# A change to a kernel

A Trainium2 kernel in raw Bass. Each change is traced through the code before it is run; then its result is given, and at the end why.

## The inputs

From the reference program:

~~~python
D_MODEL = 1024
BATCH = 1
SEQ = 2048
DEPTH = 1
DEC_BATCH = 8
DEC_SEQ = 4
PAST_LEN = 16384
PAGE_SIZE = 128
POOL_WIDTH = D_MODEL
POOL_WINDOWS = (2, 4, 8, 16)
N_POOL_GROUPS = len(POOL_WINDOWS)
POOL_GROUP_DIM = POOL_WIDTH // N_POOL_GROUPS
POOL_BUF = max(POOL_WINDOWS) - 1
RET_HEADS = 4
RET_QK_DIM = D_MODEL // RET_HEADS
RET_V_DIM = 2 * D_MODEL // RET_HEADS
RET_QK_WIDTH = RET_HEADS * RET_QK_DIM
RET_V_WIDTH = RET_HEADS * RET_V_DIM
RET_CHUNK = 128
ROPE_BASE = 10000.0
EPS = 1e-6
IN_WIDTHS = (POOL_WIDTH, POOL_WIDTH, RET_QK_WIDTH, RET_QK_WIDTH, RET_V_WIDTH, RET_V_WIDTH, 2 * D_MODEL)
IN_WIDTH = sum(IN_WIDTHS)
IN_SPLITS = tuple(int(s) for s in np.cumsum(IN_WIDTHS)[:-1])
kernel_name = "pool_retention_gated_hybrid_step"
_drawn_inputs = setup_inputs
def setup_inputs(seed: int = 0) -> dict:
    key = jax.random.key(seed)
    ks = jax.random.split(key, 16)
    f32 = jnp.float32
    nrm = jax.random.normal
    return {
        "x_prompt": nrm(ks[0], (BATCH, SEQ, D_MODEL), f32),
        "x_sample": nrm(ks[1], (DEC_BATCH, DEC_SEQ, D_MODEL), f32),
        "state_pool": nrm(ks[2], (DEPTH, DEC_BATCH, POOL_BUF, POOL_WIDTH), f32),
        "state_ret": 0.1 * nrm(ks[3], (DEPTH, DEC_BATCH, RET_HEADS, RET_QK_DIM, RET_V_DIM), f32),
        "g_norm": 1.0 + 0.02 * nrm(ks[4], (DEPTH, D_MODEL), f32),
        "w_in": nrm(ks[5], (DEPTH, D_MODEL, IN_WIDTH), f32) * D_MODEL ** -0.5,
        "b_gate": 0.02 * nrm(ks[6], (DEPTH, 2 * D_MODEL), f32),
        "w_pool_group": nrm(ks[7], (DEPTH, N_POOL_GROUPS, POOL_GROUP_DIM, POOL_GROUP_DIM), f32) * POOL_GROUP_DIM ** -0.5,
        "pool_scale": 1.0 + 0.02 * nrm(ks[8], (DEPTH, POOL_WIDTH), f32),
        "gn_ret": 1.0 + 0.02 * nrm(ks[9], (DEPTH, RET_V_WIDTH), f32),
        "w_branch_pool": nrm(ks[10], (DEPTH, POOL_WIDTH, D_MODEL), f32) * POOL_WIDTH ** -0.5,
        "w_branch_ret": nrm(ks[11], (DEPTH, RET_V_WIDTH, D_MODEL), f32) * RET_V_WIDTH ** -0.5,
        "w_out": nrm(ks[12], (DEPTH, D_MODEL, D_MODEL), f32) * D_MODEL ** -0.5,
        "g_final": 1.0 + 0.02 * nrm(ks[13], (D_MODEL,), f32),
    }
def setup_inputs(seed=0):
    import zlib
    import numpy as np
    out = dict(_drawn_inputs(seed))
    spreads = {}
    factors = {'b_gate': 8.0, 'pool_scale': 8.0, 'gn_ret': 8.0, 'g_final': 2.744}
    for name, (base, spread) in spreads.items():
        noise = np.random.default_rng([zlib.crc32(name.encode()), seed]).standard_normal(out[name].shape)
        drawn = base * np.exp(spread * noise) if base else spread * noise
        out[name] = __import__('jax').numpy.asarray(drawn.astype(out[name].dtype))
    for name, factor in factors.items():
        out[name] = (out[name] * factor).astype(out[name].dtype)
    return out
~~~

## The kernel

This version passes the check below. Parts that the changes do not touch are left out, as marked.

~~~python
from contextlib import ExitStack
import numpy as np
import concourse.bass as bass
from concourse import mybir
F32 = mybir.dt.float32
F32R = mybir.dt.float32r
ALU = mybir.AluOpType
ACT = mybir.ActivationFunctionType
P = 128
D = 1024
SEQ = 2048
T = 512
NB = SEQ // T
NT = T // P
KT = D // P
HEADS = 4
DK = 256
DV = 512
CHUNK = 256
NC = T // CHUNK
GROUPS = 4
WINDOWS = (2, 4, 8, 16)
GW = D // GROUPS
HIST = max(WINDOWS) - 1
SB = 8
ST = 4
S = SB * ST
# ... lines 28 to 31 left out
NS = 2
KH = KT // 2
PROD = 7
A11B11, A12B21, S2T2, S1T1, S3T3, S4B22, A22T4 = range(PROD)
# ... lines 36 to 49 left out
NJ = len(FIRST)
ALL = NS * NJ
# ... lines 52 to 54 left out
def kind(j):
    return JOBS[j][0]
# ... lines 57 to 60 left out
    return sum(kind(i) in kinds for i in range(j))
# ... lines 62 to 73 left out
LAST_UNITS |= {first + KT - 1: (name, 4 * p + 4) for name, pair in (("bp", (BP0, BP1)), ("out", (OUT0, OUT1)))
               for p, first in enumerate(pair)}
SROWS = 96
SCOLS = 3 * P
# ... lines 78 to 83 stand in the diff
    inv = (np.float32(10000.0) ** (-np.arange(0, DK, 2, dtype=np.float32) / np.float32(DK))).astype(np.float32)
    def angles(pos):
# ... lines 86 to 91 left out
    rope = np.zeros((HEADS, 2, NS, P, 2, 2 * T), np.float32)
    for h in range(HEADS):
        for i, scale in enumerate((g[h] ** (local + 1.0), g[h] ** -(local + 1.0) * DK ** -0.5)):
# ... lines 95 to 115 left out
    return {
        "c_rope": rope, "c_mask": mask, "c_count": count.reshape(P, -1),
        "c_ident": np.eye(P, dtype=np.float32),
        "c_sample_cos": two(dcos), "c_sample_sin": two(dsin),
        "c_sample": sample, "c_sample_decay": sample_decay, "c_sample_mask": sample_mask, "c_sample_row": row,
# ... lines 121 to 134 stand in the diff
        place = [16512]
        def at(name, shape, dt=F32):
# ... lines 137 to 150 left out
        base = place[0]
# ... lines 152 to 175 left out
        sm_out = at("sm_out", [SROWS, SCOLS])
# ... lines 177 to 226 left out
        stats = at("stats", [P, NT, 6])
        mean_var = at("mean_var", [P, NT, 2])
        var_eps = at("var_eps", [P, NT])
# ... lines 230 to 241 left out
        og = at("og", [P, NT, DV])
# ... lines 243 to 272 left out
        s_p = [at(f"s_p{i}", [P, 4, 2, SCOLS]) for i in range(2)]
        s_pt = at("s_pt", [S, 6, 2, SCOLS])
# ... lines 275 to 286 left out
        s_c = at("s_c", [P, HEADS, 3])
# ... lines 288 to 299 left out
        s_v = at("s_v", [P, DV], F32R)
        s_v_whole = at("s_v_whole", [S, DV])
        s_norm = at("s_norm", [S, DV])
        s_og = at("s_og", [S, DV])
# ... lines 304 to 308 left out
        s_u = at("s_u", [S, D])
        s_z = at("s_z", [S, D])
        hist_rows = at("hist_rows", [16, D])
        banks = [ctx.enter_context(nc.psum_tensor(f"bank{i}", [P, 512], F32)) for i in range(8)]
# ... lines 313 to 323 left out
        def sem(name):
            return ctx.enter_context(nc.semaphore(name))
        ident_in, consts_in, norm_b_in, fills = (
# ... lines 327 to 333 left out
        w_summed, wa_hi_done, wa_lo_done, product = (
# ... lines 335 to 337 left out
        sx_ready, sm_mm, sm_copied, sm_stored = sem("sx_ready"), sem("sm_mm"), sem("sm_copied"), sem("sm_stored")
# ... lines 339 to 341 left out
        z_sig, z_mul, g_sig = sem("z_sig"), sem("z_mul"), sem("g_sig")
# ... lines 343 to 353 left out
        o_mm, bn_done, var_ready, o_pow, bias_ready, normed = (
            sem("o_mm"), sem("bn_done"), sem("var_ready"), sem("o_pow"), sem("bias_ready"), sem("normed"))
# ... lines 356 to 366 left out
        hist_mm, hist_copied = sem("hist_mm"), sem("hist_copied")
        s_consts_in, s_late_in, s_rest_out = sem("s_consts_in"), sem("s_late_in"), sem("s_rest_out")
        s_state_in = [sem(f"s_state_in{i}") for i in range(SB)]
        s_state_out = [sem(f"s_state_out{i}") for i in range(4)]
        s_w_in = [sem(f"s_w_in{i}") for i in range(SRING)]
        s_p_in = [sem(f"s_p_in{i}") for i in range(2)]
        s_pt_in = sem("s_pt_in")
# ... lines 374 to 397 stand in the diff
        block = ctx.enter_context(nc.Block())
        def x_place(n):
# ... lines 400 to 404 left out
        def x_operand(n, i):
            buf, sums, _last = x_place(n)
# ... lines 407 to 453 left out
        def turn_scale(j):
# ... lines 455 to 460 stand in the diff
            if n >= TURNED:
# ... lines 462 to 484 left out
        def _(sp):
# ... lines 486 to 515 left out
            def weights(j):
                if j >= 2:
                    sp.wait_ge(wa_lo_done, PROD * (j - 2) + S4B22 + 1)
# ... lines 519 to 522 left out
            def rope_tables(j):
# ... lines 524 to 528 left out
                sp.dma_start(tabs[:], io["c_rope"][h, "qk".index(what), sb]).then_inc(tabs_in, 16)
            def sample_tokens():
                sp.wait_ge(x_turned, PROD * NS * PAIRS)
                sp.dma_start(sm_x[:], io["x_sample"].rearrange("q t d -> (q t) d")).then_inc(xs_in[0], 16)
# ... lines 533 to 539 stand in the diff
                if what in ("k", "v"):
                    for q in range(4):
# ... lines 542 to 546 left out
                for t in range(2):
# ... lines 548 to 554 left out
                    elif what == "z":
                        sp.wait_ge(z_mul, 2 * before(j, "z", "zp") + t + 1)
                        sp.dma_start(z_d[b, i, part], out).then_inc(c_stored[j % 2], 16)
# ... lines 558 to 563 left out
                    elif what == "gate":
                        sp.wait_ge(g_sig, 3 * before(j, "gate") + 3)
# ... lines 566 to 605 left out
            done = PROD * (ALL - 1)
# ... lines 607 to 753 left out
            for out, src in ((s_c[:], io["c_sample"][0:HEADS].rearrange("h p n -> p h n")),
# ... lines 755 to 759 left out
                sp.dma_start(out, src, allow_slow_non_contiguous=True).then_inc(s_consts_in, 16)
            def job(h, i):
# ... lines 762 to 776 stand in the diff
                    sp.dma_start(s_pt[:, i], src).then_inc(s_pt_in, 16)
            def load_states(h):
                for q in seqs:
                    if h:
                        sp.wait_ge(s_act.sem, s_act.done("head", h - 1, f"scaled{q}"))
                    src = io["state_ret"][0, q, h].rearrange("(k p) v -> p k v", p=P)
                    sp.dma_start(s_in[:, q], src).then_inc(s_state_in[q], 16)
            def load_pair(n):
                if n >= SRING:
                    sp.wait_ge(s_w_used, n - SRING + 1)
# ... lines 787 to 794 left out
                sp.dma_start(s_w[:, n % SRING, :, 0:src.shape[-1]], src.rearrange("(k p) c -> p k c", p=P))\
                    .then_inc(s_w_in[n % SRING], 16)
            load_parts(0)
            load_states(0)
            for out, src in ((s_final_g[:], io["g_final"].rearrange("(o d) -> o d", o=1).broadcast_to([S, D])),
                             (s_gate_b[:].rearrange("p g c -> p (g c)"), io["b_gate"].broadcast_to([S, 2 * D])),
                             (s_pool_s[:], io["pool_scale"].broadcast_to([S, D])),
                             (s_x[:], io["x_sample"].rearrange("q t d -> (q t) d"))):
                sp.dma_start(out, src, allow_slow_non_contiguous=True).then_inc(s_late_in, 16)
# ... lines 804 to 816 stand in the diff
        @block.gpsimd
        def _(pool):
            pool.memset(half[:], -0.5).then_inc(fills, 1)
            pool.memset(history[:], 0.0).then_inc(fills, 1)
            pool.wait_ge(fills, 1)
# ... lines 822 to 825 left out
            def x_sums(n):
                buf, sums, _last = x_place(n)
# ... lines 828 to 833 left out
            def weight_sums(j, steps):
# ... lines 835 to 841 left out
                if 1 in steps:
                    pool.wait_ge(w_summed, 4 * j + 1)
                    if j:
                        pool.wait_ge(wa_lo_done, PROD * (j - 1) + A22T4 + 1)
# ... lines 846 to 883 left out
            for b in range(NB):
                for h in range(HEADS):
                    hb = b * HEADS + h
                    for c in range(NC):
                        pool.wait_ge(var_ready, 2 * hb + c + 1)
                        w = slice(2 * c, 2 * c + 2)
                        pool.tensor_tensor(inv_std[:, w], var_eps[:, w], half[:, 0:2], ALU.pow).then_inc(o_pow, 1)
# ... lines 891 to 893 left out
            pool.sem_inc(s_pow.sem, 1)
            def inverse_std(part, h, name):
                pool.wait_ge(s_dve.sem, s_dve.done(part, h, name))
                pool.tensor_tensor(s_small[:, 1:2], s_small[:, 0:1], half[0:S, 0:1], ALU.pow).then_inc(s_pow.sem, 1)
            pool.wait_ge(s_consts_in, 16 * 7)
            pool.memset(s_ext[:, :, :, 0:1], 0.0).then_inc(fills, 1)
            pool.memset(s_y[:], 0.0).then_inc(fills, 1)
            pool.memset(s_qm[:], 0.0).then_inc(fills, 1)
            for h in range(HEADS):
                part = s_pt
# ... lines 904 to 911 stand in the diff
                for q in seqs:
                    if q == 5:
                        inverse_std("head", h, "var_eps")
                    pool.wait_ge(s_act.sem, s_act.done("head", h, f"scaled{q}"))
                    pool.dma_start(io["ret_sample"][0, q, h].rearrange("(k p) v -> p k v", p=P), s_out[:, q % 4])\
                        .then_inc(s_state_out[q % 4], 16)
            for k in range(4):
                pool.wait_ge(s_state_out[k], HEADS * (16 * SB // 4))
            pool.wait_ge(s_act.sem, s_act.done("head", HEADS - 1, "u"))
# ... lines 921 to 924 left out
            pool.wait_ge(s_dve.sem, s_dve.done("tail", 0, "final"))
            pool.dma_start(io["y_sample"].rearrange("q t d -> (q t) d"), s_x[:]).then_inc(s_rest_out, 16)
            pool.wait_ge(s_rest_out, 16 * (SB + 2))
# ... lines 928 to 930 left out
        def _(pe):
# ... lines 932 to 942 left out
            def one_product(j, i):
                n = PROD * j + i
                bank = banks[3 * (j % 2) + (0, 1, 0, 2, 0, 2, 0)[i]]
                first = i in (A11B11, A12B21, S1T1)
# ... lines 947 to 964 left out
                for k in range(KH):
                    mm = split_product(bank[:], wa_hi[:, s, k, :], wa_lo[:, s, k, :], xa_hi[:, i, k, :],
                                       xa_lo[:, i, k, :], first and k == 0, k == KH - 1, not first)
                if j >= NJ and i in (A11B11, A12B21, S1T1, S4B22):
                    mm = sample(j, i, s)
                mm.then_inc(product, 1)
            def sample(j, i, s):
# ... lines 972 to 982 stand in the diff
                    mm = pe.matmul(out, x, wa_lo[:, s, k, :], start=False, stop=k == KH - 1, skip_group_check=True)
# ... lines 984 to 1038 left out
            def scores(hb):
# ... lines 1040 to 1054 left out
            def update(hb, c):
# ... lines 1056 to 1067 left out
            def output(hb, c):
                s, b, h = hb % 2, hb // HEADS, hb % HEADS
                cross = c or b
                first = out_bank(hb, c)
# ... lines 1072 to 1116 left out
            def group(b, g):
# ... lines 1118 to 1120 left out
                if g == 0:
                    pe.wait_ge(normed, 4 * (b + 1) * HEADS)
# ... lines 1123 to 1140 left out
            def project(b, p, kts):
                outs = ((0, 1, 6, 7), (2, 3, 4, 5))[p]
                pe.wait_ge(m_gated, KT * b + 4 * p + 4)
                for kt in kts:
# ... lines 1145 to 1147 left out
                    for i, out in enumerate(outs):
                        w = slice(i * P, (i + 1) * P)
                        mm = split_product(banks[out][:, :], m_hi[:, kt, w], m_lo[:, kt, w], w_hi[:, u % RING, :],
                                           w_lo[:, u % RING, :], kt == 0, kt == KT - 1)
                        if kt == KT - 1:
                            mm.then_inc(out_mm, 1)
# ... lines 1154 to 1160 stand in the diff
            for b in range(NB):
                for h in range(HEADS):
                    hb = b * HEADS + h
                    update(hb, 0)
# ... lines 1165 to 1190 left out
            pe.sem_inc(s_mm.sem, s_mm.credit)
            def wait(part, h, name, steps=s_dve):
                pe.wait_ge(steps.sem, steps.done(part, h, name))
# ... lines 1194 to 1199 left out
            def unit(n, k, bank, lhs, first, last, at_col=0, width=512):
                if k % 2 == 0:
                    pe.wait_ge(s_w_in[n % SRING], 16 * (n // SRING + 1))
# ... lines 1203 to 1207 left out
                for k in range(KT):
                    unit(n0 + k // 2, k, bank, lhs[:, k, :], k == 0, k == KT - 1)
# ... lines 1210 to 1217 stand in the diff
                    mm = pe.matmul(banks[0][0:S, 0:S], s_qkt[:, 2 + a, :], s_qkt[:, a, :], start=a == 0, stop=a == 1)
                mm.then_inc(s_mm.sem, 1)
# ... lines 1220 to 1222 left out
                if kt % 4 == 3:
                    mm.then_inc(hist_mm, 1)
# ... lines 1225 to 1235 stand in the diff
                    for a in range(2):
                        mm = pe.matmul(banks[((4, 5), (7, 0))[q % 2][a]][:, :], s_km[:, q, a * P:(a + 1) * P], s_v[:],
                                       start=True, stop=True)
                    mm.then_inc(s_mm.sem, 1)
                for q in seqs:
                    pe.wait_ge(s_state_in[q], h * 16 + 16)
                    for a in range(2):
                        mm = pe.matmul(banks[1][0:S, :], s_qm[:, a, q * S:(q + 1) * S], s_in[:, q, a, :],
                                       start=False, stop=q == SB - 1 and a == 1)
                    if q == SB - 1:
                        mm.then_inc(s_mm.sem, 1)
                    if q:
                        update(q - 1)
# ... lines 1249 to 1256 stand in the diff
            transposes(6, s_u[:], KT).then_inc(s_mm.sem, 1)
            wait("tail", 0, f"pooled{GROUPS - 1}")
            for g in range(GROUPS):
                for k in range(2):
                    unit(SMIX + g, k, (1, 7)[g // 2], s_pool[:, 2 * g + k].rearrange("p q t -> p (q t)"),
                         k == 0, k == 1, (g % 2) * GW, GW)
            wait("tail", 0, "gated1")
            transposes(0, s_mix[:], KT).then_inc(s_mm.sem, 1)
            wait("tail", 0, "pg_t", s_act)
            panel(SBP, 4, s_pgt)
            panel(SBP + 4, 5, s_pgt)
            wait("tail", 0, "m_added1")
            transposes(6, s_g[:, 0:2].rearrange("p g c -> p (g c)"), KT).then_inc(s_mm.sem, 1)
            wait("tail", 0, "m_t", s_act)
# ... lines 1271 to 1273 left out
        def _(act):
            def squares(n):
                _buf, sums, last = x_place(n)
# ... lines 1277 to 1285 left out
            def x_high(n, i):
                act.wait_ge(x_turned, PROD * n + i + 1)
                act.activation(xa_hi[:, i, :, n * P:(n + 1) * P], banks[1 + i][:].rearrange("p (k t) -> p k t", k=KH),
                               ACT.Copy).then_inc(x_hi_done, 1)
# ... lines 1290 to 1346 left out
            def gate(j, t, e):
# ... lines 1348 to 1351 left out
            def z_sigmoid(j, t):
# ... lines 1353 to 1358 left out
                act.activation(tmp[t][:], c_out[:, j % 2, t], ACT.Sigmoid).then_inc(z_sig, 1)
            def turn_high(j, q):
                n = 4 * before(j, "k", "v") + q
                turned_free(act, n)
                act.wait_ge(turn_mm, n + 1)
                act.activation(turned[:, n % TURNED, 0].rearrange("p i d -> p (i d)"), banks[turn_bank(j, q)][:], ACT.Copy,
                               scale=turn_scale(j)).then_inc(turn_hi, 1)
            def rope_high(j, t):
                act.wait_ge(rope_done, 2 * before(j, "q", "k") + t + 1)
                act.activation(qk_high[t][:], c_out[:, j % 2, t], ACT.Copy).then_inc(qk_hi_done, 1)
            def sample_tokens(i):
# ... lines 1370 to 1372 left out
                if i == 3:
                    act.wait_ge(x_pow, NS * PAIRS + 1)
                    act.activation(sm_n[:], sm_x[:], ACT.Copy, scale=x_inv[0:S, 0:1]).then_inc(x_normed, 1)
                if i == 6:
# ... lines 1377 to 1379 left out
                    for k in (0, 2):
                        act.activation(sx[:, :, k * S:(k + 1) * S], sm_t[:], ACT.Copy).then_inc(x_copied, 1)
# ... lines 1382 to 1388 left out
                    if n == PAIRS - 1 and i < SLOTS:
                        weight_high(i)
# ... lines 1391 to 1402 stand in the diff
                    if kind(j) == "gate":
                        if i == S2T2:
                            gate(j, 0, 0)
                        if i == S4B22:
# ... lines 1407 to 1418 left out
                    if j == NJ - 1:
# ... lines 1420 to 1433 stand in the diff
                act.wait_ge(raw_in[u % RAW], 16 * (u // RAW + 1))
                if u >= RING:
# ... lines 1436 to 1438 left out
                act.activation(w_hi[:, u % RING, 0:width], raw[:, u % RAW, 0:width], ACT.Copy).then_inc(w_hi_done, 1)
# ... lines 1440 to 1442 left out
            def state_high(hb, c):
# ... lines 1444 to 1452 left out
                act.activation(st_hi[:], state[:, hb % HEADS], ACT.Copy).then_inc(st_hi_done, 1)
            def scores_high(hb, c):
                act.wait_ge(sc_masked, 2 * hb + c + 1)
                act.activation(sc_hi[:, c, :], sc[:, c, :], ACT.Copy).then_inc(sc_hi_done, 1)
            def normalize(hb, c):
# ... lines 1458 to 1460 left out
                for t in range(2):
                    i = 2 * c + t
                    act.activation(og[:, i, :], banks[out_bank(hb, c) + t][:], ACT.Identity, scale=inv_std[:, i:i + 1],
                                   bias=norm_bias[:, i:i + 1]).then_inc(normed, 1)
# ... lines 1465 to 1545 left out
            act.sem_inc(s_act.sem, s_act.credit)
            def do(out, in_, func=ACT.Copy, **k):
                act.activation(out, in_, func, **k).then_inc(s_act.sem, 1)
            def wait(part, h, name, steps=s_dve):
                act.wait_ge(steps.sem, steps.done(part, h, name))
            def used(n):
                act.wait_ge(s_w_used, n)
            def scaled(h, q):
                wait("head", h, f"new{q}_1")
                n = SB * h + q
# ... lines 1556 to 1563 stand in the diff
                do(s_qkt[:].rearrange("p s t -> p (s t)"), banks[7][:, 0:4 * S])
# ... lines 1565 to 1584 stand in the diff
            wait("tail", 0, "pg_t", s_mm)
            do(s_pgt[:].rearrange("p k t -> p (k t)"), banks[0][:, 0:KT * S])
            wait("tail", 0, "m_t", s_mm)
            do(s_mt[:].rearrange("p k t -> p (k t)"), banks[6][:, 0:KT * S])
            wait("tail", 0, "x1")
            do(s_sq[:], s_x[:], ACT.Square, accum_out=s_small[:, 2:3])
        @block.vector
        def _(dve):
            def tt(out, a, b_, op, s):
                return dve.tensor_tensor(out, a, b_, op).then_inc(s, 1)
            def x_variance(n):
# ... lines 1596 to 1599 left out
                dve.tensor_scalar(x_var[:, w], x_sum[:, w], 1.0 / D, EPS, ALU.mult, ALU.add).then_inc(x_var_ready, 1)
# ... lines 1601 to 1608 left out
            def x_sums(n):
                buf, sums, _last = x_place(n)
# ... lines 1611 to 1653 left out
            def rope(j, t, steps):
# ... lines 1655 to 1674 left out
            def windows(j, t):
# ... lines 1676 to 1704 left out
                first = sb == 0 and t == 0
# ... lines 1706 to 1713 left out
            def turn_low(j, q):
                n = 4 * before(j, "k", "v") + q
                turned_free(dve, n)
                dve.wait_ge(turn_hi, n + 1)
                dve.scalar_tensor_tensor(out=turned[:, n % TURNED, 1].rearrange("p i d -> p (i d)"),
                                         in0=banks[turn_bank(j, q)][:], scalar=turn_scale(j),
                                         in1=turned[:, n % TURNED, 0].rearrange("p i d -> p (i d)").bitcast(F32),
                                         op0=ALU.mult, op1=ALU.subtract).then_inc(turn_lo, 1)
# ... lines 1722 to 1753 left out
            for j in range(ALL):
                for i in range(PROD):
                    evict(j, i)
                    weight_low(PROD * j + i + SLOTS)
                    if j and kind(j - 1) in ("q", "k") and i < 2:
# ... lines 1759 to 1766 stand in the diff
                    if kind(j) in ("q", "k") and i >= S4B22:
                        rope(j, 0, (i - S4B22,))
                    if i == S4B22 and kind(j) == "u":
# ... lines 1770 to 1880 left out
            def merge(b, p):
                for c in range(5):
                    d = 4 * p + c
                    if c < 4:
                        dve.wait_ge(bp_mm, KT * b + d + 1)
                        dve.wait_ge(sg_arrived[d // 2], 16 * (2 * b + 2))
                        part = sg[:, d // 2, d % 2, :]
# ... lines 1888 to 1906 left out
            def final(b):
# ... lines 1908 to 1994 left out
            dve.sem_inc(s_dve.sem, s_dve.credit)
            def st(out, a, b_, op):
                dve.tensor_tensor(out, a, b_, op).then_inc(s_dve.sem, 1)
            def stt(out, in0, scalar, in1, op0, op1):
                dve.scalar_tensor_tensor(out=out, in0=in0, scalar=scalar, in1=in1, op0=op0, op1=op1)\
                    .then_inc(s_dve.sem, 1)
            def wait(part, h, name, steps=s_dve):
                dve.wait_ge(steps.sem, steps.done(part, h, name))
            dve.wait_ge(s_consts_in, 16 * 7)
            dve.wait_ge(fills, 3)
            wait("once", 0, "hist", s_mm)
            for k in range(2):
                for_hist = banks[5 + k][:, 0:4 * SB * HIST].rearrange("p (k q r) -> p k q r", k=4, q=SB)
                dve.tensor_copy(s_ext[:, 4 * k:4 * k + 4, :, 1:16], for_hist).then_inc(s_dve.sem, 1)
            for k in range(2):
                dve.wait_ge(hist_mm, k + 1)
                dve.tensor_copy(hist_rows[:, k * 512:(k + 1) * 512], banks[2 + k][0:16, :]).then_inc(hist_copied, 1)
# ... lines 2012 to 2037 stand in the diff
                    st(s_k[w, :], k[w, :], s_k[w, :].bitcast(F32), ALU.subtract)
                wait("head", h, "k_low1")
                for q in seqs:
                    dve.tensor_scalar(s_km[:, q, :], s_k[:].bitcast(F32),
                                      s_row[:, q:q + 1], None, ALU.mult).then_inc(s_dve.sem, 1)
                wait("head", h, "qk_t", s_act)
                own = s_qm[:].rearrange("p a (q r) -> p a q r", r=S + ST)[:, :, :, 0:ST]
                dve.tensor_copy(own, s_qkt[:, 0:2, :].rearrange("p a (q t) -> p a q t", t=ST)).then_inc(s_dve.sem, 1)
                wait("head", h, "scores", s_mm)
# ... lines 2047 to 2054 stand in the diff
                        st(s_in[:, q, a, :], banks[((4, 5), (7, 0))[q % 2][a]][:], s_in[:, q, a, :], ALU.add)
                for q in range(6):
                    add_update(q)
                wait("head", h, "o", s_mm)
                dve.bn_stats(s_small[:, 8:14], banks[1][0:S, :]).then_inc(s_dve.sem, 1)
                wait("head", h, "stats")
                dve.bn_aggr(s_small[:, 6:8], s_small[:, 8:14]).then_inc(s_dve.sem, 1)
                wait("head", h, "mean_var")
# ... lines 2063 to 2068 stand in the diff
                stt(s_small[:, 4:5], s_small[:, 6:7], -1.0, s_small[:, 3:4], ALU.mult, ALU.mult)
                for q in (6, 7):
                    add_update(q)
                wait("head", h, "z_sig", s_act)
                rest = s_pt
                og = s_og[:].rearrange("p (j c) -> p j c", j=2)
                st(og, rest[:, 0:2, 0, P:], og, ALU.mult)
# ... lines 2076 to 2084 stand in the diff
                if h == 0:
                    dve.wait_ge(s_late_in, 16 * 4)
                g = s_g[:, h, :].rearrange("p (j c) -> p j c", j=2)
                st(g, rest[:, 4:6, 0, P:], s_gate_b[:, h, :].rearrange("p (j c) -> p j c", j=2), ALU.add)
                for p in range(2):
                    w = slice(p * 512, (p + 1) * 512)
                    used(4 * h + 2 * p + 2)
                    if p == 0 and h:
                        wait("head", h - 1, "y1")
                    st(s_y[:, w], banks[2 + p][0:S, :], s_y[:, w], ALU.add)
            wait("tail", 0, "u_t", s_mm)
            dve.tensor_copy(s_ext[:, :, :, 16:20], banks[6][:, 0:KT * S].rearrange("p (k q t) -> p k q t", k=KT, t=ST))\
                .then_inc(s_dve.sem, 1)
            src, dst, valid = s_ext, s_wa, 0
            for g in range(GROUPS):
                wait("tail", 0, f"window{g - 1}" if g else "u_t")
# ... lines 2101 to 2104 left out
            for g in range(GROUPS):
                k = slice(2 * g, 2 * g + 2)
                wait("tail", 0, f"window{GROUPS - 1}")
                stt(s_pool[:, k], (s_wa, s_wb)[g % 2][:, k, :, 16:20], 1.0 / WINDOWS[g], s_ext[:, k, :, 16:20],
                    ALU.mult, ALU.subtract)
            for p in range(2):
                w = slice(p * 512, (p + 1) * 512)
                wait("tail", 0, f"gate{2 + p}", s_act)
                wait("tail", 0, None)
# ... lines 2114 to 2157 left out
~~~

## The check

Each version is built for the chip and then run in the instruction-level simulator with its race detector on. The run must end, and the outputs must be finite and agree with the reference within bounds. A version can fail by a data race, a semaphore race, a deadlock, NaN or inf, wrong values, a read of memory that it has not written, or a refusal by the build. The simulator fills memory that was never written with NaN and refuses most reads of bytes that still belong to an earlier tile.

## Change 1, to the kernel above

~~~diff
--- before.py
+++ after.py
@@ -78,6 +78,11 @@
 SRING = 6
 SQ, SV0, SK, SV1, SZP, SU, SZ0, SZ1 = range(8)
 SMIX, SBP, SOUT, SPAIRS = 16, 20, 28, 36
+MM_FRONT = ["qk_t", "scores"]
+ACT_FRONT = ["k_high", "qk_t", "v_whole", "v_high"]
+DVE_SUMS = ["p_sum0", "p_sum1"]
+DVE_ROPE = [f"rope{k}" for k in range(6)]
+DVE_FRONT = ["k_low0", "k_low1"] + [f"km{q}" for q in range(SB)] + ["qm", "masked", "v_low"]
 def gammas():
     return 1.0 - 2.0 ** (-5.0 - np.arange(HEADS, dtype=np.float64))
 def shape_constants():
@@ -121,14 +126,19 @@
     }
 class Steps:
     credit = 1
-    def __init__(self, sem, once, head, tail):
-        self.sem, self.names = sem, {"once": once, "head": head, "tail": tail}
+    def __init__(self, sem, once, head, tail, front=()):
+        self.sem, self.names, self.front = sem, {"once": once, "head": head, "tail": tail}, front
         self.length = {k: len(v) for k, v in self.names.items()}
     def done(self, part, h, name):
+        if part == "head" and name in self.front:
+            part, h = ("head", h - 1) if h else ("once", 0)
+        names = self.names[part]
+        if part == "head" and h == HEADS - 1:
+            names = [n for n in names if n not in self.front]
         base = 1 + (0 if part == "once" else self.length["once"])
         if part == "tail":
-            base += HEADS * self.length["head"]
-        k = self.names[part].index(name) + 1 if name else 0
+            base += HEADS * self.length["head"] - len(self.front)
+        k = names.index(name) + 1 if name else 0
         return h * self.length["head"] + (base + k) if part == "head" else base + k
 def build(nc, io):
     with ExitStack() as ctx:
@@ -374,24 +384,22 @@
         s_w_used, s_pt_sum = sem("s_w_used"), sem("s_pt_sum")
         seqs = range(SB)
         s_pow = Steps(sem("s_pow"), [], ["o"], ["out"])
-        s_mm = Steps(sem("s_mm"), ["hist"],
-                     ["qk_t", "scores"] + [f"update{q}" for q in range(6)] + ["o", "update6", "update7", "og_t"],
-                     ["u_t", "pg_t", "m_t"])
-        s_act = Steps(sem("s_act"), [],
-                      ["k_high", "qk_t", "v_whole", "v_high"] + [f"scaled{q}" for q in range(5)]
-                      + ["normed"] + [f"scaled{q}" for q in range(5, SB)] + ["z_sig", "u", "zp_sig"],
-                      ["gate0", "gate1", "gate2", "gate3", "pg_t", "m_t", "squared"])
-        s_dve = Steps(sem("s_dve"), ["hist0", "hist1"],
-                      ["p_sum0", "p_sum1"] + [f"rope{k}" for k in range(6)] + ["k_low0", "k_low1"]
-                      + [f"km{q}" for q in seqs]
-                      + ["qm", "masked", "v_low"] + [f"new{q}_{a}" for q in range(6) for a in range(2)]
-                      + ["stats", "mean_var", "var", "var_eps", "scale", "bias"]
+        s_mm = Steps(sem("s_mm"), ["hist"] + MM_FRONT,
+                     [f"update{q}" for q in range(6)] + ["o", "update6", "update7", "og_t"] + MM_FRONT,
+                     ["u_t", "pg_t", "m_t"], MM_FRONT)
+        s_act = Steps(sem("s_act"), ACT_FRONT,
+                      [f"scaled{q}" for q in range(5)] + ["z_sig", "u", "zp_sig", "normed"]
+                      + [f"scaled{q}" for q in range(5, SB)] + ACT_FRONT,
+                      ["gate0", "gate1", "gate2", "gate3", "pg_t", "m_t", "squared"], ACT_FRONT)
+        s_dve = Steps(sem("s_dve"), ["hist0", "hist1"] + DVE_SUMS + DVE_ROPE + DVE_FRONT,
+                      [f"new{q}_{a}" for q in range(6) for a in range(2)]
+                      + ["stats", "mean_var", "var", "var_eps"] + DVE_SUMS + ["scale", "bias"]
                       + [f"new{q}_{a}" for q in (6, 7) for a in range(2)]
-                      + ["z_silu", "og", "og_t", "zp_silu", "gate", "y0", "y1"],
+                      + ["z_silu", "og"] + DVE_ROPE + ["og_t"] + DVE_FRONT + ["zp_silu", "gate", "y0", "y1"],
                       ["u_t"] + [f"window{k}" for k in range(GROUPS)] + [f"pooled{g}" for g in range(GROUPS)]
                       + ["gate_y0", "gate_y1",
                          "mixed0", "mixed1", "gated0", "gated1", "m_gated0", "m_added0", "m_gated1", "m_added1",
-                         "x0", "x1", "var", "final"])
+                         "x0", "x1", "var", "final"], DVE_SUMS + DVE_ROPE + DVE_FRONT)
         w_in = io["w_in"][0]
         gamma = gammas()
         last_h = NB * HEADS
@@ -455,6 +463,8 @@
             return float(gamma[JOBS[j][1]] ** CHUNK) if kind(j) == "k" else 1.0
         def turn_bank(j, q):
             return 6 + q % 2 if j < NJ else 7
+        def turn_slot(j):
+            return 2 if j <= NJ else 1
         def turned_free(engine, n):
             if n >= 4 * before(NJ, "k", "v"):
                 new_operands(engine, NJ)
@@ -533,7 +543,7 @@
                 sp.dma_start(sm_g[:], io["g_norm"][0].rearrange("(k p) -> p k", p=P),
                              allow_slow_non_contiguous=True).then_inc(xs_in[0], 16)
             def store_sample(j):
-                sp.wait_ge(sm_copied, 2 * (j - NJ) + 2)
+                sp.wait_ge(sm_copied, j - NJ + 1)
                 sp.dma_start(sp_d[j - NJ], sm_out[:]).then_inc(sm_stored, 16)
             def store(j):
                 what, i, part = JOBS[j]
@@ -762,15 +772,15 @@
                 return sp_d[2 * HEADS - 1 + 8 * h + i][0:2 * S].rearrange("(r t) c -> t r c", r=2)
             def load_parts(h):
                 if h >= 2:
-                    sp.wait_ge(s_dve.sem, s_dve.done("head", h - 1, None))
-                    sp.wait_ge(s_act.sem, s_act.done("head", h - 1, None))
+                    sp.wait_ge(s_dve.sem, s_dve.done("head", h - 2, "v_low"))
+                    sp.wait_ge(s_act.sem, s_act.done("head", h - 2, "v_high"))
                 for i, part in enumerate((SQ, SK, SV0, SV1)):
                     for c in range(COPIES):
                         sp.dma_start(s_p[h % 2][c * S:(c + 1) * S, i], job(h, part)).then_inc(s_p_in[h % 2], 16)
             def load_rest(h):
                 if h:
                     sp.wait_ge(s_dve.sem, s_dve.done("head", h - 1, "gate"))
-                    sp.wait_ge(s_act.sem, s_act.done("head", h, None))
+                    sp.wait_ge(s_act.sem, s_act.done("head", h - 1, "zp_sig"))
                 gates = [sp_d[g if g < 2 * HEADS - 1 else NJ - 1][0:2 * S].rearrange("(r t) c -> t r c", r=2)
                          for g in (2 * h, 2 * h + 1)]
                 for i, src in enumerate((job(h, SZ0), job(h, SZ1), job(h, SZP), job(h, SU), *gates)):
@@ -804,13 +814,15 @@
             sp.dma_start(io["pool_sample"][0][:, 0:HIST - ST, :], io["state_pool"][0][:, ST:HIST, :])\
                 .then_inc(state_stored, 16)
             load_rest(0)
-            for n in range(4):
+            for n in range(SRING):
                 load_pair(n)
+            load_parts(1)
             for h in range(1, HEADS):
-                load_parts(h)
                 load_states(h)
+                if h + 1 < HEADS:
+                    load_parts(h + 1)
                 load_rest(h)
-                for n in range(4 * h, 4 * h + 4):
+                for n in range(4 * h + SRING - 4, min(4 * h + SRING, SMIX)):
                     load_pair(n)
             for n in range(SMIX, SPAIRS):
                 load_pair(n)
@@ -904,8 +916,9 @@
                 pool.wait_ge(s_pt_in, 16 * 6 * (h + 1))
                 pool.tensor_tensor(part[:, :, 0], part[:, :, 0], part[:, :, 1], ALU.add).then_inc(s_pt_sum, 1)
                 pool.wait_ge(s_pt_sum, 2 * h + 1)
-                pool.tensor_tensor(part[:, :, 0, 2 * P:], part[:, :, 0, 2 * P:], part[:, :, 0, 0:P], ALU.add)\
-                    .then_inc(s_pt_sum, 1)
+                both = part[:, :, 0, P:].rearrange("p n (j c) -> p n j c", j=2)
+                first = part[:, :, 0, 0:P].rearrange("p n (j c) -> p n j c", j=1).broadcast_to([S, 6, 2, P])
+                pool.tensor_tensor(both, both, first, ALU.add).then_inc(s_pt_sum, 1)
                 if h == 0:
                     pool.wait_ge(hist_copied, 2)
                     pool.dma_start(io["pool_prompt"][0, 0], hist_rows[1:16, :]).then_inc(s_rest_out, 16)
@@ -972,11 +985,9 @@
                 n = j - NJ
                 if i == A11B11:
                     pe.wait_ge(sx_ready, 1)
-                    if n:
-                        pe.wait_ge(sm_copied, 2 * n)
-                if i == A12B21:
-                    pe.wait_ge(sm_copied, 2 * n + 1)
-                out = banks[6][0:SROWS, 0:P] if i in (A11B11, A12B21) else banks[6][0:SROWS, P:2 * P]
+                    pe.wait_ge(sm_copied, n)
+                c = {A11B11: 0, A12B21: 1}.get(i, 2)
+                out = banks[6][0:SROWS, c * P:(c + 1) * P]
                 for k in range(KH):
                     x = sx[:, k + (0 if i in (A11B11, S1T1) else KH), :]
                     pe.matmul(out, x, wa_hi[:, s, k, :], start=i == A11B11 and k == 0, stop=False, skip_group_check=True)
@@ -1154,7 +1165,7 @@
                     if kt < KT - 1:
                         mm.then_inc(unit_used, 1)
             pe.wait_ge(turn_lo, 4 * before(ALL, "k", "v"))
-            pe.wait_ge(sm_copied, 2 * NJ)
+            pe.wait_ge(sm_copied, NJ)
             scores(0)
             for done in (c11_done, c12_done, c21_done, c22_done):
                 pe.wait_ge(done, ALL)
@@ -1210,8 +1221,9 @@
             pe.wait_ge(out_squared, KT * NB)
             pe.wait_ge(s_consts_in, 16 * 7)
             def front(h):
-                pe.wait_ge(fills, 5)
                 wait("head", h, "rope5")
+                if h:
+                    wait("head", h - 1, "new7_1")
                 transposes(7, s_qk[0:S].rearrange("p s a f -> p (s a f)"), 4).then_inc(s_mm.sem, 1)
                 wait("head", h, "qk_t", s_act)
                 for a in range(2):
@@ -1225,11 +1237,14 @@
             for k in range(2):
                 mm = transposes(5 + k, s_old[:, k * 512:(k + 1) * 512], 4)
             mm.then_inc(s_mm.sem, 1)
-            wait("once", 0, "hist1")
+            pe.wait_ge(hist_copied, 2)
+            front(0)
+            pe.wait_ge(fills, 5)
             for h in range(HEADS):
-                front(h)
-                wait("head", h, "masked")
+                wait("head", h, "v_low")
                 wait("head", h, "v_whole", s_act)
+                if h:
+                    wait("head", h - 1, "normed", s_act)
                 pe.matmul(banks[1][0:S, :], s_sc[:], s_v_whole[:], start=True, stop=False)
                 def update(q):
                     wait("head", h, f"new{q - 2}_1" if q >= 2 else "v_low")
@@ -1249,8 +1264,12 @@
                 update(SB - 1)
                 wait("head", h, "og")
                 transposes(6, s_og[:], 4).then_inc(s_mm.sem, 1)
+                if h + 1 < HEADS:
+                    front(h + 1)
                 wait("head", h, "og_t")
                 for p in range(2):
+                    if h:
+                        wait("head", h - 1, f"y{p}")
                     for v in range(4):
                         unit(4 * h + 2 * p + v // 2, v, 2 + p, s_ogt[:, v, :], v == 0, v == 3)
             wait("head", HEADS - 1, "u", s_act)
@@ -1391,12 +1410,18 @@
             act.wait_ge(consts_in, 16 * 4)
             for j in range(ALL):
                 for i in range(PROD):
+                    if j >= NJ and i == A22T4:
+                        act.wait_ge(product, PROD * j + S4B22 + 1)
+                        if j > NJ:
+                            act.wait_ge(sm_stored, 16 * (j - NJ))
+                        act.activation(sm_out[:], banks[6][0:SROWS, 0:SCOLS], ACT.Copy).then_inc(sm_copied, 1)
                     evict(j, i)
                     weight_high(PROD * j + i + SLOTS)
                     if i == 0 and j and kind(j - 1) in ("z", "zp"):
                         z_sigmoid(j - 1, 1)
-                    if j and kind(j - 1) in ("k", "v") and 2 <= i < 6:
-                        turn_high(j - 1, i - 2)
+                    q = i - turn_slot(j)
+                    if j and kind(j - 1) in ("k", "v") and 0 <= q < 4:
+                        turn_high(j - 1, q)
                     for t in range(2):
                         if i == 2 * t and j and kind(j - 1) in ("q", "k"):
                             rope_high(j - 1, t)
@@ -1420,14 +1445,6 @@
                         x_new_high(i)
                     if j == NJ - 2:
                         sample_tokens(i)
-                    if j >= NJ and i == A11B11:
-                        act.wait_ge(product, PROD * j + A11B11 + 1)
-                        if j > NJ:
-                            act.wait_ge(sm_stored, 16 * (j - NJ))
-                        act.activation(sm_out[:, 0:P], banks[6][0:SROWS, 0:P], ACT.Copy).then_inc(sm_copied, 1)
-                    if j >= NJ and i == A22T4:
-                        act.wait_ge(product, PROD * j + S4B22 + 1)
-                        act.activation(sm_out[:, P:], banks[6][0:SROWS, 0:2 * P], ACT.Copy).then_inc(sm_copied, 1)
             def high(u):
                 if u >= NB * UB:
                     return
@@ -1556,8 +1573,7 @@
                 if n >= 4:
                     act.wait_ge(s_state_out[q % 4], 16 * (n // 4))
                 do(s_out[:, q % 4], s_in[:, q], scale=s_decay[:, h:h + 1])
-            act.wait_ge(s_consts_in, 16 * 7)
-            for h in range(HEADS):
+            def front(h):
                 wait("head", h, "rope5")
                 do(s_k[:], s_qk[:, 1].rearrange("p a f -> p (a f)"))
                 wait("head", h, "qk_t", s_mm)
@@ -1565,20 +1581,25 @@
                 v = s_p[h % 2][:, 2:4, 0, P:]
                 do(s_v_whole[:].rearrange("p (j c) -> p j c", j=2), v[0:S], scale=s_c[0:S, h, 0:1])
                 do(s_v[:].rearrange("p (j c) -> p j c", j=2), v, scale=s_c[:, h, 0:1])
+            act.wait_ge(s_consts_in, 16 * 7)
+            front(0)
+            for h in range(HEADS):
                 for q in range(5):
                     scaled(h, q)
+                act.wait_ge(s_pt_sum, 2 * h + 2)
+                part = s_pt
+                if h:
+                    wait("head", h - 1, "og_t", s_mm)
+                do(s_og[:].rearrange("p (j c) -> p j c", j=2), part[:, 0:2, 0, P:], ACT.Sigmoid)
+                w = slice(h * GW, (h + 1) * GW)
+                do(s_u[:, w], part[:, 3, 0, P:])
+                do(s_z[:, w], part[:, 2, 0, P:], ACT.Sigmoid)
                 wait("head", h, "bias")
                 do(s_norm[:], banks[1][0:S, :], ACT.Identity, scale=s_small[:, 3:4], bias=s_small[:, 4:5])
                 for q in range(5, SB):
                     scaled(h, q)
-                act.wait_ge(s_pt_sum, 2 * h + 2)
-                part = s_pt
-                if h:
-                    wait("head", h - 1, "og")
-                do(s_og[:].rearrange("p (j c) -> p j c", j=2), part[:, 0:2, 0, P:], ACT.Sigmoid)
-                w = slice(h * GW, (h + 1) * GW)
-                do(s_u[:, w], part[:, 3, 0, P:])
-                do(s_z[:, w], part[:, 2, 0, P:], ACT.Sigmoid)
+                if h + 1 < HEADS:
+                    front(h + 1)
             for k in range(4):
                 wait("head", HEADS - 1, "gate")
                 do(s_g[:, k, :], s_g[:, k, :], ACT.Sigmoid)
@@ -1759,8 +1780,9 @@
                         rope(j - 1, 1, (i,))
                     if i == A11B11 and j and kind(j - 1) == "u":
                         windows(j - 1, 1)
-                    if j and kind(j - 1) in ("k", "v") and 2 <= i < 6:
-                        turn_low(j - 1, i - 2)
+                    q = i - turn_slot(j)
+                    if j and kind(j - 1) in ("k", "v") and 0 <= q < 4:
+                        turn_low(j - 1, q)
                     for t in range(2):
                         if j and (kind(j - 1), i) in (("q", 2 + 2 * t), ("k", 3 + 2 * t)):
                             rope_low(j - 1, t)
@@ -2012,26 +2034,30 @@
             dve.wait_ge(fills, 5)
             def used(n):
                 dve.wait_ge(s_w_used, n)
-            for h in range(HEADS):
+            def sums(h):
                 part = s_p[h % 2]
                 dve.wait_ge(s_p_in[h % 2], 16 * 4 * COPIES * (h // 2 + 1))
-                if h == 0:
-                    dve.wait_ge(s_consts_in, 16 * 7)
-                else:
-                    wait("head", h - 1, "qk_t", s_mm)
-                    wait("head", h - 1, "v_high", s_act)
                 st(part[:, :, 0], part[:, :, 0], part[:, :, 1], ALU.add)
                 wait("head", h, "p_sum0")
-                st(part[:, :, 0, 2 * P:], part[:, :, 0, 2 * P:], part[:, :, 0, 0:P], ALU.add)
+                both = part[:, :, 0, P:].rearrange("p n (j c) -> p n j c", j=2)
+                first = part[:, :, 0, 0:P].rearrange("p n (j c) -> p n j c", j=1).broadcast_to([P, 4, 2, P])
+                st(both, both, first, ALU.add)
+            def ropes(h):
+                if h:
+                    wait("head", h - 1, "qk_t", s_mm)
+                    wait("head", h - 1, "k_high", s_act)
                 wait("head", h, "p_sum1")
-                qk = part[:, 0:2, 0, P:].rearrange("p s (a f) -> p s a f", a=2)
+                qk = s_p[h % 2][:, 0:2, 0, P:].rearrange("p s (a f) -> p s a f", a=2)
                 for k, (a, t) in enumerate(((0, s_cos), (1, s_sin), (0, s_sin), (1, s_cos))):
                     st(s_rot[:, k], qk[:, :, a, :], t[:], ALU.mult)
                 wait("head", h, "rope3")
                 st(s_qk[:, :, 0, :], s_rot[:, 0], s_rot[:, 1], ALU.subtract)
                 st(s_qk[:, :, 1, :], s_rot[:, 2], s_rot[:, 3], ALU.add)
+            def front(h):
                 wait("head", h, "rope5")
                 wait("head", h, "k_high", s_act)
+                if h:
+                    wait("head", h - 1, "update7", s_mm)
                 k = s_qk[:, 1].rearrange("p a f -> p (a f)")
                 for c in (1, 3):
                     w = slice(c * S, (c + 1) * S)
@@ -2047,8 +2073,13 @@
                 st(s_sc[:], banks[0][0:S, 0:S], s_mask[:], ALU.mult)
                 wait("head", h, "v_high", s_act)
                 w = slice(2 * S, 4 * S)
-                stt(s_v[w, :].rearrange("p (j c) -> p j c", j=2), part[w, 2:4, 0, P:], s_c[w, h, 0:1],
+                stt(s_v[w, :].rearrange("p (j c) -> p j c", j=2), s_p[h % 2][w, 2:4, 0, P:], s_c[w, h, 0:1],
                     s_v[w, :].bitcast(F32).rearrange("p (j c) -> p j c", j=2), ALU.mult, ALU.subtract)
+            dve.wait_ge(s_consts_in, 16 * 7)
+            sums(0)
+            ropes(0)
+            front(0)
+            for h in range(HEADS):
                 def add_update(q):
                     wait("head", h, f"update{q}", s_mm)
                     for a in range(2):
@@ -2063,6 +2094,8 @@
                 st(s_small[:, 5:6], s_small[:, 7:8], s_c[0:S, h, 2:3], ALU.mult)
                 wait("head", h, "var")
                 dve.tensor_scalar(s_small[:, 0:1], s_small[:, 5:6], EPS, None, ALU.add).then_inc(s_dve.sem, 1)
+                if h + 1 < HEADS:
+                    sums(h + 1)
                 wait("head", h, "o", s_pow)
                 st(s_small[:, 3:4], s_small[:, 1:2], s_c[0:S, h, 1:2], ALU.mult)
                 wait("head", h, "scale")
@@ -2076,9 +2109,13 @@
                 wait("head", h, "z_silu")
                 wait("head", h, "normed", s_act)
                 st(s_og[:], s_norm[:], s_og[:], ALU.mult)
+                if h + 1 < HEADS:
+                    ropes(h + 1)
                 wait("head", h, "og_t", s_mm)
                 st(s_ogt[:], banks[6][:, 0:4 * S].rearrange("p (k t) -> p k t", t=S),
                    ret_g[:, h, :].rearrange("p (k o) -> p k o", o=1).broadcast_to([P, 4, S]), ALU.mult)
+                if h + 1 < HEADS:
+                    front(h + 1)
                 wait("head", h, "zp_sig", s_act)
                 w = slice(h * GW, (h + 1) * GW)
                 st(s_z[:, w], rest[:, 2, 0, P:], s_z[:, w], ALU.mult)
~~~

### Trace

1. Hunks in order.
- Constants: MM_FRONT (2 names), ACT_FRONT (4), DVE_SUMS (2), DVE_ROPE (6), DVE_FRONT (13).
- `Steps`: a front name of head h is looked up in head h-1 (or "once"); the last head drops the front names; the tail base loses `len(front)`.
- Step lists of s_mm, s_act, s_dve reordered.
- `turn_slot(j)`: turn copies from slot 1 for j > NJ.
- `store_sample`: sm_copied counts 1 per job.
- `load_parts`, `load_rest`: new waits; SP order puts `load_parts(h+1)` early and six weight pairs first.
- Pool: column block 0 of s_pt is added to blocks 1 and 2.
- PE `sample`: bank 6 in three column blocks; waits on sm_copied n and NJ.
- PE `front`: moved ahead; banks 7, 0; new waits on new7_1, v_low, normed, y{p}.
- ACT: one sm_out copy before `evict` at A22T4; `front`; z_sig/u/zp_sig before normed.
- DVE: turn slot; `sums`, `ropes`, `front` split and moved ahead.

2. Do the counts match the issue order? s_dve: once = 2+2+6+13 = 23; head = 12+4+2+2+4+2+6+1+13+4 = 50; front = 21. Issue order in head h: new0..5, four statistics, sums(h+1), scale, bias, new6/7, z_silu, og, ropes(h+1), og_t, front(h+1), zp_silu, gate, y0, y1, which is the list. done(head,0,"y1") = 24+50 = 74. Head 3 has 29 names: y1 = 150+24+29 = 203; tail base 24+200-21 = 203. s_mm: once 3, head 12; og_t of head 3 = 36+4+10 = 50, tail base 4+48-2 = 50. s_act: once 4, head 5+4+3+4 = 16, tail base 5+64-4 = 65 = 48+5+12. All three agree. done(head,1,"v_low") maps to head 0 and names the front(1) instruction, so h means the data head throughout.

3. Bank 6 in `sample`. Order per job: A11B11 (cols 0:128, `start` at k=0), A12B21 (128:256), S1T1 then S4B22 (256:384). The Trainium skill, "PSUM — Partial Sum Buffer", states that a first matmul clears the written bits over the whole bank on its quadrants, and later matmuls overwrite where the bit is clear. SROWS = 96 is three quadrants for every matmul; the blocks have disjoint columns; S4B22 adds to S1T1. Can the next job overwrite before the copy? `pe.wait_ge(sm_copied, n)` at A11B11 of job n needs n copies: n=1 needs the copy of job 0, last n = NJ-1 needs NJ-1; the copy waits `product >= PROD*j + S4B22 + 1`. sm_out reuse is closed by `act.wait_ge(sm_stored, 16 * (j - NJ))`; the store of job n waits n+1; the final PE wait is NJ. The old block 1 held A11B11+A12B21; block 1 now holds A12B21 and step 1's broadcast add supplies block 0, so both halves equal the old values. The broadcast source (cols 0:P) is disjoint from the written cols P:3P.

4. Turn slots. For j ≤ NJ the slot stays 2, with bank 6 possible only for job j-1 < NJ. Job NJ-1 is likely a gate, so job NJ copies no turns from bank 6. For j > NJ the copies of bank 7 run at i = 1..4, gated by `turn_mm` and `turn_hi`; earlier consumption adds no hazard. Whether PE issues the turn matmuls early enough lies in left-out lines.

5. SP. Can the early loads block? `load_pair` 0..5 has no ring wait; h=1 loads 6..9, h=2 10..13, h=3 14..15, then 16 on: each once. Pair 9 waits s_w_used ≥ 4, given by head 0's y matmuls, which need only pairs 0..3. `load_parts(2)` at h=1 waits v_low(0), v_high(0), the last readers of s_p[0] (ropes(0) precedes v_low on VectorE). `load_parts(3)` waits v_low(1), issued inside DVE head 0. s_p_in[0] has 16·4·COPIES per load, and load 2 starts after sums(0) passed. `load_rest(h)` waits gate(h-1) and zp_sig(h-1), the last readers of s_pt. `load_rest(1)` sits behind `load_states(1)` (scaled7 of head 0), which does not need s_pt of head 1; no cycle.

6. PE front(h+1) and banks 7, 0. Updates with odd q write (7,0); new7_1(h) is the last reader, and PE waits for it. Scores in bank 0 follow in the same function. update1(h+1) overwrites banks 7 and 0: it waits v_low(h+1), which comes after masked on VectorE and after `wait qk_t s_act` in DVE front. For h=0, `pe.wait_ge(hist_copied, 2)` replaces hist1; those copies follow hist0/hist1 on VectorE, so banks 5, 6, 2, 3 are drained. `fills >= 5` still precedes the s_qm read.

7. Removed implicit orders. Bank 1: `wait normed(h-1)` before the start matmul; normed itself waits bias, after the statistics. Banks 2, 3: y{p}(h-1) waited. Bank 6: the og_t(h) transposes wait og(h), later on VectorE than og_t(h-1). s_ogt: og_t(h) on DVE waits the transposes, which follow the y matmuls of h-1 in matmul order. s_g, s_y unchanged.

8. DVE moved work. ropes(h+1) writes s_qk after waits on qk_t(h) (PE) and k_high(h); DVE's own reader k_low(h) was waited by `k_low1`. s_rot readers rope4/5(h) were waited by rope5. front(h+1) writes s_km, s_qm, s_sc, s_v after `update7(h)` of s_mm, which follows the o and first matmuls. km(h) reads of s_k against k_low(h+1): a wait on k_high(h+1) chains to rope5(h+1).

9. ACT front(h+1). s_k write waits rope5(h+1), later than km(h). s_qkt write waits qk_t(h+1) of PE, after scores(h); qm(h) precedes rope5(h+1). s_v and s_v_whole writes follow that same qk_t wait, and PE issued those transposes after update7(h) and waited new7_1(h). The read of s_p[(h+1)%2] is covered by rope5 after p_sum1.

10. s_og. z_sig(h) now precedes normed(h); it waits og_t(h-1) of PE, the last reader, which itself waited og(h-1). s_norm write: `wait bias(h)` on DVE is after og(h-1). Cycle test: z_sig(h) waits s_pt_sum 2h+2; Pool issues those sums at the top of head h, before its scaled waits, needing only load_rest(h). Pool's pow at q=5 needs var_eps(h) and scaled4; scaled5 comes after normed, which needs bias, which needs the pow. The chain is open. sums(h+1) between var_eps and scale needs `load_parts(h+1)`, issued before `load_rest(h)`. PE front(h+1) waits rope5(h+1), which DVE issues before its og_t(h) wait; ACT front(h+1) follows scaled7(h), whose s_state_out wait depends on Pool having passed the pow. DVE front(h+1) needs k_high(h+1) and scores(h+1), both reachable.

11. Weighing. Counts agree, values are reconstructed, and no cycle appears in printed lines. The riskiest new access is ACT's overwrite of s_v in front(h+1) against update7(h) on PE, closed by `wait("head", h, "qk_t", s_mm)` together with `wait("head", h - 1, "new7_1")` in PE front. The residual risk sits in the left-out turn matmul placement of step 4. The version is expected to pass.

Verdict before the run: it passes the check (chance of passing: 72 in 100).

### Result

The version passed the check.

## Why change 1 passed

A near version failed with a semaphore race:

~~~text
SemaphoreRace: Pool (I-3415) waits for semaphore $253 s_dve >= 190, which can be met by DVE (I-30827) (incremented it to 185), DVE (I-30828) (incremented it to 186), DVE (I-30830) (incremented it to 187), DVE (I-30832) (incremented it to 188), DVE (I-30834) (incremented it to 189), DVE (I-30836) (incremented it to 190) and also by DVE (I-30827) (incremented it to 185), DVE (I-30828) (incremented it to 186), DVE (I-30830) (incremented it to 187), DVE (I-30832) (incremented it to 188), DVE (I-30834) (incremented it to 189), DVE (I-30837) (incremented it to 192): on hardware the wait may pass after either.
~~~

From that version to this one:

~~~diff
--- before.py
+++ after.py
@@ -133,8 +133,11 @@
         if part == "head" and name in self.front:
             part, h = ("head", h - 1) if h else ("once", 0)
+        names = self.names[part]
+        if part == "head" and h == HEADS - 1:
+            names = [n for n in names if n not in self.front]
         base = 1 + (0 if part == "once" else self.length["once"])
         if part == "tail":
-            base += HEADS * self.length["head"]
-        k = self.names[part].index(name) + 1 if name else 0
+            base += HEADS * self.length["head"] - len(self.front)
+        k = names.index(name) + 1 if name else 0
         return h * self.length["head"] + (base + k) if part == "head" else base + k
 def build(nc, io):
@@ -1270,5 +1273,4 @@
                     for v in range(4):
                         unit(4 * h + 2 * p + v // 2, v, 2 + p, s_ogt[:, v, :], v == 0, v == 3)
-            pe.sem_inc(s_mm.sem, len(MM_FRONT))
             wait("head", HEADS - 1, "u", s_act)
             transposes(6, s_u[:], KT).then_inc(s_mm.sem, 1)
@@ -1599,5 +1601,4 @@
                 if h + 1 < HEADS:
                     front(h + 1)
-            act.sem_inc(s_act.sem, len(ACT_FRONT))
             for k in range(4):
                 wait("head", HEADS - 1, "gate")
@@ -2096,6 +2097,4 @@
                 if h + 1 < HEADS:
                     sums(h + 1)
-                else:
-                    dve.sem_inc(s_dve.sem, len(DVE_SUMS))
                 wait("head", h, "o", s_pow)
                 st(s_small[:, 3:4], s_small[:, 1:2], s_c[0:S, h, 1:2], ALU.mult)
@@ -2113,6 +2112,4 @@
                 if h + 1 < HEADS:
                     ropes(h + 1)
-                else:
-                    dve.sem_inc(s_dve.sem, len(DVE_ROPE))
                 wait("head", h, "og_t", s_mm)
                 st(s_ogt[:], banks[6][:, 0:4 * S].rearrange("p (k t) -> p k t", t=S),
@@ -2120,6 +2117,4 @@
                 if h + 1 < HEADS:
                     front(h + 1)
-                else:
-                    dve.sem_inc(s_dve.sem, len(DVE_FRONT))
                 wait("head", h, "zp_sig", s_act)
                 w = slice(h * GW, (h + 1) * GW)
~~~

The fragile place is the `s_dve` numbering in the last head, which issues no `sums`, `ropes` or `front`. `names = [n for n in names if n not in self.front]` and `- len(self.front)` remove those 21 names, so every number waited for is reached by an engine instruction's own increment.

The near version kept the names and padded the count, with `dve.sem_inc(s_dve.sem, len(DVE_SUMS))` directly behind the `var_eps` instruction. Pool's `inverse_std` waits for `var_eps` of head 3: 3·50 + 24 + 16 = 190, the number in the message. I-30836 (to 190) is likely that `tensor_scalar`, and I-30837 (to 192) likely the padding of 2. `wait("head", h, "var")` leaves the count at 189, so the padding alone gives 191.

The rule comes from the Trainium skill, "PSUM — Partial Sum Buffer": a sequencer-only increment waits for earlier instructions to be dispatched, not completed. The message agrees. Pool's pow could then read `s_small[:, 0:1]` before it is written (on a chip: not run).

The passing kernel keeps `dve.sem_inc(s_dve.sem, s_dve.credit)`. It is issued before any counted instruction, so no counted work is in flight for it to overtake.

The trace in hindsight. Step 2 decided it; 203, 50 and 65 recount correctly. Step 11 ranked `s_v` riskiest, while the near version broke at the last head's count.

Step 10 is false twice, harmlessly. "issued before `load_rest(h)`": for h = 0, `load_parts(1)` follows `load_rest(0)` and six pair loads, none of which waits in the printed lines. "depends on Pool having passed the pow": `scaled(h, 7)` waits `s_state_out[3]` ≥ 16·(2h+1), the store of q = 3, which Pool issues before the pow at q = 5.

Step 4 rested on left-out lines (the turn matmuls, the kind of job NJ-1). Steps 6, 7 and 9 took VectorE issue order as completion order. The pass settles both doubts for the simulator only.

To carry over. When work is moved ahead so that the last trip issues fewer counted instructions, recount the wait targets for that trip and the tail. Check that the gap is closed in the numbering, not by a `sem_inc` placed behind an instruction whose completion another engine awaits on the same semaphore, with nothing that orders the `sem_inc` after that completion or after the other engine's wait.
